# A change to a kernel

A Trainium2 kernel in Tile. Each change is traced through the code before it is run; then its result is given, and at the end why.

## The inputs

From the reference program:

~~~python
D_MODEL = 1024
BATCH = 1
SEQ = 512
DEPTH = 2
MLA_HEADS = 8
MLA_NOPE_DIM = 128
MLA_ROPE_DIM = 64
MLA_V_DIM = 128
MLA_Q_RANK = 384
MLA_KV_RANK = 256
ROPE_THETA = 10000.0
SWA_Q_HEADS = 16
SWA_KV_HEADS = 4
SWA_HEAD_DIM = 64
WINDOW = 128
REL_BUCKETS = 32
REL_MAX_DIST = 128
D_FF = 4 * D_MODEL
BLOCK = 128
LN_EPS = 1e-5
RMS_EPS = 1e-6
kernel_name = 'yoco_mla_swa_sink_t5_deepnorm'
_drawn_inputs = setup_inputs
def setup_inputs(seed: int = 0) -> dict:
    key = jax.random.key(seed)
    ks = jax.random.split(key, 20)
    n_a = DEPTH // 2
    n_b = DEPTH - n_a
    beta = (8 * DEPTH) ** -0.25
    f32 = jnp.float32
    def nrm(k, shape, fan_in, gain=1.0):
        return jax.random.normal(k, shape, f32) * (gain * fan_in ** -0.5)
    in_w = MLA_Q_RANK + MLA_KV_RANK + MLA_ROPE_DIM
    kv_k = nrm(ks[8], (D_MODEL, 1, SWA_KV_HEADS * SWA_HEAD_DIM), D_MODEL)
    kv_v = nrm(ks[9], (D_MODEL, 1, SWA_KV_HEADS * SWA_HEAD_DIM), D_MODEL, beta)
    return {
        'x': jax.random.normal(ks[0], (BATCH, SEQ, D_MODEL), f32),
        'mla_w_in': nrm(ks[1], (n_a, D_MODEL, in_w), D_MODEL),
        'mla_g_q': 1.0 + 0.05 * jax.random.normal(ks[2], (n_a, MLA_Q_RANK), f32),
        'mla_g_kv': 1.0 + 0.05 * jax.random.normal(ks[3], (n_a, MLA_KV_RANK), f32),
        'mla_w_uq': nrm(ks[4], (n_a, MLA_Q_RANK, MLA_HEADS, MLA_NOPE_DIM + MLA_ROPE_DIM), MLA_Q_RANK),
        'mla_w_uk': nrm(ks[5], (n_a, MLA_KV_RANK, MLA_HEADS, MLA_NOPE_DIM), MLA_KV_RANK),
        'mla_w_uv': nrm(ks[6], (n_a, MLA_KV_RANK, MLA_HEADS, MLA_V_DIM), MLA_KV_RANK, beta),
        'mla_w_o': nrm(ks[7], (n_a, MLA_HEADS * MLA_V_DIM, D_MODEL), MLA_HEADS * MLA_V_DIM, beta),
        'kv_w_shared': jnp.concatenate([kv_k, kv_v], axis=1).reshape(D_MODEL, 2 * SWA_KV_HEADS * SWA_HEAD_DIM),
        'swa_w_q': nrm(ks[10], (n_b, D_MODEL, SWA_Q_HEADS * SWA_HEAD_DIM), D_MODEL),
        'swa_sinks': 0.5 * jax.random.normal(ks[11], (n_b, SWA_Q_HEADS), f32),
        'swa_w_o': nrm(ks[12], (n_b, SWA_Q_HEADS * SWA_HEAD_DIM, D_MODEL), SWA_Q_HEADS * SWA_HEAD_DIM, beta),
        'rel_bias': 0.5 * jax.random.normal(ks[13], (REL_BUCKETS, SWA_Q_HEADS), f32),
        'mlp_w_up': nrm(ks[14], (DEPTH, D_MODEL, D_FF), D_MODEL),
        'mlp_w_down': nrm(ks[15], (DEPTH, D_FF, D_MODEL), D_FF, beta),
        'ln_mix_g': 1.0 + 0.05 * jax.random.normal(ks[16], (DEPTH, D_MODEL), f32),
        'ln_mix_b': 0.02 * jax.random.normal(ks[17], (DEPTH, D_MODEL), f32),
        'ln_mlp_g': 1.0 + 0.05 * jax.random.normal(ks[18], (DEPTH, D_MODEL), f32),
        'ln_mlp_b': 0.02 * jax.random.normal(ks[19], (DEPTH, D_MODEL), f32),
    }
def setup_inputs(seed=0):
    import zlib
    import numpy as np
    out = dict(_drawn_inputs(seed))
    spreads = {}
    factors = {'mla_g_q': 8.0, 'mla_g_kv': 8.0, 'mla_w_uk': 2.722, 'swa_sinks': 22.926, 'rel_bias': 4.223}
    for name, (base, spread) in spreads.items():
        noise = np.random.default_rng([zlib.crc32(name.encode()), seed]).standard_normal(out[name].shape)
        drawn = base * np.exp(spread * noise) if base else spread * noise
        out[name] = __import__('jax').numpy.asarray(drawn.astype(out[name].dtype))
    for name, factor in factors.items():
        out[name] = (out[name] * factor).astype(out[name].dtype)
    return out
~~~

## The kernel

This version passes the check below. Parts that the changes do not touch are left out, as marked.

~~~python
import math
from contextlib import ExitStack
import numpy as np
import concourse.bass as bass
from concourse import mybir
F32 = mybir.dt.float32
F32R = mybir.dt.float32r
AF = mybir.ActivationFunctionType
ALU = mybir.AluOpType
PSUM = bass.MemoryType.PSUM
DRAM = bass.MemoryType.DRAM
P = 128
D = 1024
S = 512
NT = S // P
KD = D // P
QR, KVR = 384, 256
H = 8
NOPE, ROPE = 128, 64
FF = 4096
NFF = 4
SQH, SKVH, SHD = 16, 4, 64
GRP = SQH // SKVH
ALPHA = math.sqrt(2.0)
MLA_SCALE = (NOPE + ROPE) ** -0.5
SWA_SCALE = SHD ** -0.5
NEG = -3.0e38
LN_EPS, RMS_EPS = 1e-5, 1e-6
BANDW = 384
POOL_O, POOL_SO = (0, 2), (0, 1, 2)
# ... lines 31 to 37 stand in the diff
def build(tc, nc, io, out):
    with ExitStack() as top:
        cp = top.enter_context(tc.tile_pool(name="cp", bufs=1))
        wp = top.enter_context(tc.tile_pool(name="wp", bufs=1))
        xp = top.enter_context(tc.tile_pool(name="xp", bufs=1))
        sp = top.enter_context(tc.tile_pool(name="sp", bufs=1))
        ps = top.enter_context(tc.tile_pool(name="ps", bufs=1, space=PSUM))
        dr = top.enter_context(tc.tile_pool(name="dr", bufs=1, space=DRAM))
        n_names = [0]
        lo, hi = slice(0, 64), slice(64, 128)
        def nm(s):
            n_names[0] += 1
            return f"{s}_{n_names[0]}"
        def bank(cols=512, tag="mm", bufs=6):
            return ps.tile([P, cols], F32, tag=tag, bufs=bufs, name=nm(tag), padded_shape=[P, 512])
        def tbank():
            return bank(512, "tr", 2)
        def f32(ap):
            return ap.bitcast(F32)
        def split(dst_h, dst_l, src, engine=None, keep=False):
            high = nc.scalar.activation(dst_h, src, AF.Copy)
            if keep:
                pe(high)
            low = (engine or nc.vector).tensor_sub(dst_l, src, f32(dst_h))
            if pinned[0] and engine in (None, nc.vector):
                pe(low)
            return high, low
        def behind(pair):
            both = ExitStack()
            for ins in pair or ():
# ... lines 68 to 71 left out
        pinned = [False]
        def pin(ins):
            if pinned[0]:
                pe(ins)
        def group(dst, pairs, first=True, last=True, **kw):
            for i, (st, mv) in enumerate(pairs):
                pe(nc.tensor.matmul(
                    dst, st, mv, start=first and i == 0, stop=last and i == len(pairs) - 1, **kw
                ))
        def three(sh, sl, mh, ml):
            return [(sh, mh), (sh, ml), (sl, mh)]
        stream, off_ring = [], []
        fetchers, at_hand, fetched = {}, {}, set()
        def tiles_of_weights(aside=None):
            if aside:
                return aside()
            wh = wp.tile([P, 1024], F32R, tag="wh", bufs=4, name=nm("wh"))
            wl = wp.tile([P, 1024], F32R, tag="wl", bufs=4, name=nm("wl"))
            return wh, wl
        def raw_tile():
            return wp.tile([P, 1024], F32, tag="raw", bufs=2, name=nm("raw"))
        def queue(name, ap, low=nc.vector):
            index = len(stream)
            def make(pieces=1, between=None):
                cols = ap.shape[-1]
                raw = at_hand.pop(index) if index in at_hand else raw_tile()
                wh, wl = tiles_of_weights()
                for j in range(pieces):
                    c = slice(j * cols // pieces, (j + 1) * cols // pieces)
                    if between:
                        between(j)
                    if index not in fetched:
                        pe(nc.sync.dma_start(raw[:, c], ap[:, c]))
                    split(wh[:, c], wl[:, c], raw[:, c], low)
                return wh, wl
            def fetch(raw):
                at_hand[index] = raw
                fetched.add(index)
                pe(nc.sync.dma_start(raw[:, : ap.shape[-1]], ap))
            fetchers[index] = fetch
            stream.append((name, make))
            off_ring.append(False)
        def aside_of(i):
            mp = mlp_pool[0]
            if i == 3:
                return [mp.tile([P, 1024], F32R, tag=tag, bufs=1, name=nm("w_" + tag)) for tag in ("a11", "a21")]
            tag, bufs = (("fac", 3), ("quada", 1), ("quadb", 1))[i]
# ... lines 119 to 125 stand in the diff
                    if (key, a) == ("U", "a"):
                        quads[a] = xp.tile([P, 4, 512], F32, tag="xt", bufs=8, name=nm("wq"))
                    elif (key, a) == ("U", "b"):
                        quads[a] = xtok.tile([P, 4, 512], F32, tag="gb", bufs=1, name=nm("wq"))
                    else:
                        quads[a] = mlp_pool[0].tile([P, 4, 512], F32, tag="quad" + a, bufs=1, name=nm("wq"))
                return quads[a][:, 2 * jp : 2 * jp + 2, :]
            def flat(ap):
# ... lines 134 to 141 stand in the diff
            def loaded(a, jp, at, *more, aside=None):
                pe(nc.sync.dma_start(half(a, jp), chunk(*at, jp)))
                return grown(a, jp, *more, aside=aside)
            def alone(jp, aside=None):
                raw = raw_tile()
                pe(nc.sync.dma_start(raw.rearrange("p (a b) -> p a b", a=2), chunk(1, 0, jp)))
                wh, wl = tiles_of_weights(aside)
                split(wh, wl, raw)
                return wh, wl
            of = {
# ... lines 152 to 158 stand in the diff
            }
            def add(n, asides=(None, None)):
                for jp, aside in enumerate(asides):
                    make = (lambda jp=jp, aside=aside: of[n](jp, aside)) if aside else (lambda jp=jp: of[n](jp))
                    stream.append((name, make))
                    off_ring.append(aside is not None)
            return add
        def steps_of():
            rows = [(-1, FIRST_STEPS)] + [(q, STEPS) for q in range(NFF - 2)] + [(NFF - 2, LAST_STEPS)]
            for q, row in rows:
                for x in row.split():
                    yield x[0], q + ("'" in x), int(x[-1])
        for kp in range(4):
            queue("w_kv", io["w_kv"][kp])
        for kp in range(4):
            queue("w_q", io["w_q"][kp])
        queue("w_uv", io["w_uv"][0])
        queue("w_h", io["w_h"][0])
        queue("w_qr", io["w_qr"][0], nc.gpsimd)
        queue("w_qr", io["w_qr"][1][:, 0:512], nc.gpsimd)
        for h in range(1, H):
            if h == 4:
                queue("w_uv", io["w_uv"][1])
            queue("w_h", io["w_h"][h], nc.gpsimd)
        for c in range(8):
            queue("w_o", io["w_o"][c], nc.gpsimd if c in POOL_O else nc.vector)
        holds = []
        def mlp_stream(l):
            holds.append(len(stream) + 1)
            def up(q):
                return lambda r, c, jp: io["up"][
                    l, q * 8 + 4 * c + 2 * jp : q * 8 + 4 * c + 2 * jp + 2, :, r * 512 : (r + 1) * 512
                ].rearrange("c p x -> p c x")
            def down(q):
                return lambda r, c, jp: io["down"][l, q * 8 + 4 * c + 2 * (1 - r) + jp].rearrange(
# ... lines 194 to 207 stand in the diff
        first_sq = len(stream)
        for m in range(8):
            queue("w_sq", io["w_sq"][m], nc.gpsimd if m else nc.vector)
            if m == 0:
                for half_ in range(2):
                    queue("w_v", io["w_v"][half_])
        for c in range(8):
            queue("w_so", io["w_so"][c], nc.gpsimd if c in POOL_SO else nc.vector)
        mlp_stream(1)
        ready = {}
        state = {"next": 0, "at": 0, "hold": 0}
        AHEAD = 4
        def prep(i, *pieces):
            name, make = stream[i]
            ready[i] = (name, *make(*pieces))
        def prepare(n):
            state["hold"] += n
            while state["next"] < state["hold"]:
                prep(state["next"])
                state["next"] += 1
        def weights(name):
            i = state["at"]
            state["at"] += 1
            while state["next"] < len(stream):
                on_ring = len([j for j in range(i, state["next"] + 1) if not off_ring[j]])
                if on_ring > AHEAD or state["next"] >= state["hold"] or (off_ring[state["next"]] and mlp_pool[0] is None):
                    break
                prep(state["next"])
                state["next"] += 1
            got, wh, wl = ready.pop(i)
            assert got == name
            return wh, wl
        def xt_pair():
            hs = [xp.tile([P, 4, S], F32R, tag="xt", bufs=8, name=nm("xth")) for _ in range(2)]
            ls = [xp.tile([P, 4, S], F32R, tag="xt", bufs=8, name=nm("xtl")) for _ in range(2)]
            return hs, ls
        class Feat:
            def __init__(self):
                self.hs, self.ls = xt_pair()
            def h(self, k, cols=slice(0, S)):
                return self.hs[k // 4][:, k % 4, cols]
            def l(self, k, cols=slice(0, S)):
                return self.ls[k // 4][:, k % 4, cols]
            def turn(self, t):
                turn_tokens(t, self)
        zeros = cp.tile([P, P + 512], F32R, name="zeros")
        nc.gpsimd.memset(f32(zeros), 0.0)
        b = bank()
        group(b, [(zeros[:, :P], zeros[:, P:])] * WARM)
        x0 = Feat()
        xraw = [xp.tile([P, 4, S], F32, tag="xt", bufs=8, name=nm("xraw")) for _ in range(2)]
        def load_x(k, n):
            at = k // 4, slice(k % 4, k % 4 + n)
            src = xraw[at[0]][:, at[1], :]
            pe(nc.sync.dma_start(src, io["xT"][:, k : k + n, :]))
            split(x0.hs[at[0]][:, at[1], :], x0.ls[at[0]][:, at[1], :], src)
        state["hold"] = len(stream)
        prep(0, 2, lambda j: load_x(j, 1))
        spare = [xp.tile([P, 2, 1024], F32, tag="xt", bufs=8, name=nm("spare")) for _ in range(2)]
# ... lines 267 to 273 left out
        state["next"] = 4
        ident = cp.tile([P, P], F32, name="ident")
        pe(nc.sync.dma_start(ident, io["ident"]))
        gq = cp.tile([P, 3], F32, name="gq")
        pe(nc.sync.dma_start(gq, io["g_q"]))
        gkv = cp.tile([P, 2], F32, name="gkv")
        pe(nc.sync.dma_start(gkv, io["g_kv"]))
        sink = cp.tile([P, SQH], F32, name="sink")
        pe(nc.sync.dma_start(sink, io["sinks"].partition_broadcast(P)))
        relb = cp.tile([33, SQH], F32, name="relb")
        nc.gpsimd.memset(relb[32:33, :], 1.0)
        small = nc.sync.dma_start(relb[0:32, :], io["rel"])
        pe(small)
        half = cp.tile([P, 1], F32, name="half")
        nc.gpsimd.memset(half, -0.5)
        sink8 = cp.tile([P, SQH], F32, name="sink8")
        nc.vector.tensor_scalar(sink8, sink, 8.0, None, ALU.mult)
        def rsqrt_of(v):
            r = sp.tile([P, 1], F32, tag="rs", bufs=8, name=nm("rs"))
            nc.gpsimd.tensor_tensor(r, v, half, ALU.pow)
            return r
        xs = [None] * NT
        def load_gb(g, b):
            gb = xtok.tile([P, 2, D], F32, tag="gb", bufs=1, name=nm("gb"))
            pe(nc.sync.dma_start(gb[:, 0, :], g.partition_broadcast(P)))
            pe(nc.sync.dma_start(gb[:, 1, :], b.partition_broadcast(P)))
            return gb
        def layer_norm(t, gb, dst):
            x = xs[t]
            mv = sp.tile([P, 2], F32, tag="mv", bufs=4, name=nm("mv"))
            pin(nc.vector.bn_aggr(mv, stats[t]))
            stats[t] = None
            v = sp.tile([P, 1], F32, tag="v", bufs=8, name=nm("v"))
            pin(nc.vector.tensor_scalar(v, mv[:, 1:2], LN_EPS, None, ALU.add))
            r = rsqrt_of(v)
            pin(nc.vector.scalar_tensor_tensor(x, x, mv[:, 0:1], gb[:, 0, :], ALU.subtract, ALU.mult))
            n = 2 if dst is None and t == NT - 1 else 1
            for i in range(n):
                c = slice(i * D // n, (i + 1) * D // n)
                pin(nc.vector.scalar_tensor_tensor(x[:, c], x[:, c], r, gb[:, 1, c], ALU.mult, ALU.add))
                if dst is None:
                    nc.sync.dma_start(out[t * P : (t + 1) * P, c], x[:, c])
        def turn_tokens(t, dst):
            tk = slice(t * P, (t + 1) * P)
            for n in range(2):
                pt = tbank().rearrange("p (a b) -> p a b", a=4)
                for a in range(4):
                    k = n * 4 + a
                    pe(nc.tensor.transpose(pt[:, a, :], xs[t][:, k * P : (k + 1) * P], ident))
# ... lines 323 to 326 left out
            def h(self, k, cols):
                return self.hs[k // 4][:, k % 4, cols]
            def l(self, k, cols):
                return self.ls[k // 4][:, k % 4, cols]
        class TokMajor:
# ... lines 332 to 334 left out
            def group(self, b, t, kp, w, cols=slice(0, 512)):
                tk = slice(t * P, (t + 1) * P)
                wh, wl = w
                for kk in range(2):
                    k, c = 2 * kp + kk, slice(kk * 512 + cols.start, kk * 512 + cols.stop)
                    group(b, three(self.src.h(k, tk), self.src.l(k, tk), wh[:, c], wl[:, c]), k == 0, k == 7)
# ... lines 341 to 349 left out
            def finish(self, gb=None, dst=None, early=None):
                for kp in range(4):
                    for t in range(NT):
                        if (t, kp) not in self.done:
                            self.part(t, kp)
                if gb is not None:
                    gb = gb()
                    ws = [weights(self.name) for _ in range(4)]
                    for t in range(NT):
                        n = 2 if dst is None and t == NT - 1 else 1
                        for i in range(n):
                            c = slice(i * 512 // n, (i + 1) * 512 // n)
                            b = bank(512 // n)
                            for kp in range(4):
                                self.group(b, t, kp, ws[kp], c)
                            pinned[0] = early
                            with tc.high_priority():
                                self.evac(t, slice(512 + c.start, 512 + c.stop), b)
                            pinned[0] = False
                        pinned[0] = early
                        with tc.high_priority():
                            layer_norm(t, gb, dst)
                        if early:
                            prepare(early[t])
                        pinned[0] = False
                        if dst is not None and t in (1, 2):
                            with tc.high_priority():
                                dst.turn(t - 1)
                else:
                    bs = [bank() for _ in range(NT)]
                    for kp in range(4):
                        w = weights(self.name)
                        for t in range(NT):
                            self.group(bs[t], t, kp, w)
                    for t in range(NT):
                        self.evac(t, slice(512, D), bs[t])
# ... lines 386 to 409 left out
        def count(t, c):
            n = 256 if t == NT - 1 else 512
            if stats[t] is None:
                stats[t] = sp.tile([P, D // n, 6], F32, tag="bn", bufs=4, name=nm("bn"), padded_shape=[P, 4, 6])
            for i in range(c.start // n, c.stop // n):
                pin(nc.vector.bn_stats(stats[t][:, i, :], xs[t][:, i * n : (i + 1) * n]))
        def add_scaled(t, c, b):
            pin(nc.vector.scalar_tensor_tensor(xs[t][:, c], xs[t][:, c], ALPHA, b, ALU.mult, ALU.add))
        def add_plain(t, c, b):
            nc.vector.tensor_add(xs[t][:, c], b, xs[t][:, c])
# ... lines 420 to 422 left out
        def add_last(t, c, b):
            add_plain(t, c, b)
            count(t, c)
        def feat_major(src, w, dst, cols=slice(0, S), ks=range(KD)):
            wh, wl = w
# ... lines 428 to 430 left out
        def begin(src, chunks):
            state["hold"] = len(stream)
            ws = [weights(name) for name, _ in chunks]
            for half_ in range(2):
                cols = slice(half_ * 256, half_ * 256 + 256)
                for i, (_, evac) in enumerate(chunks):
                    b = bank(256)
                    early = half_ == 0 and i == len(chunks) - 1
# ... lines 439 to 447 left out
        class Factors:
# ... lines 449 to 452 left out
            def sum(self, n, a11, a12, a21, a22):
                if n == 5:
                    self.a = self.scratch()
                    nc.vector.tensor_sub(self.a, a21, a22)
                    return self.a
                if n == 3:
                    nc.vector.tensor_sub(self.a, self.a, a11)
                    self.b = self.scratch()
                    nc.vector.tensor_add(self.b, a12, self.a)
                    return self.b
                if n == 7:
                    nc.vector.tensor_sub(self.b, a11, a21)
                    return self.b
                return {1: a11, 2: a12, 4: a22, 6: self.a if n == 6 else None}[n]
        class XFactors(Factors):
# ... lines 468 to 471 left out
            def part(self, n, p):
                at = {1: (0, 0), 2: (0, 1), 5: (1, 0), 3: (1, 1), 6: (2, 0), 7: (2, 1), 4: (3, p)}[n]
                tile = (at[0], p if n != 4 else 0)
                if tile not in self.tiles:
                    self.tiles[tile] = xp.tile([P, 2, 4, 256], F32R, tag="xt", bufs=8, name=nm(("xth", "xtl")[p]))
                return self.tiles[tile][:, at[1]]
            def turn(self, t):
                half_, tk = t // 2, slice(t % 2 * P, (t % 2 + 1) * P)
                if t % 2 == 0:
                    self.xf[half_] = self.mp.tile([P, 2, 4, 256], F32R, tag="fac", bufs=3, name=nm("xf"))
                pts = []
                for n in range(2):
                    pt = tbank().rearrange("p (a b) -> p a b", a=4)
                    pts.append(pt)
                    for a in range(4):
                        k = n * 4 + a
                        pe(nc.tensor.transpose(pt[:, a, :], xs[t][:, k * P : (k + 1) * P], ident))
                    if half_ == 0:
                        split(self.part(n + 1, 0)[:, :, tk], self.part(n + 1, 1)[:, :, tk], pt)
                    nc.scalar.activation(f32(self.xf[half_][:, n, :, tk]), pt, AF.Copy)
                if half_ == 1:
                    if t % 2 == 0:
                        self.a = self.scratch()
                    nc.vector.tensor_sub(self.a[:, :, tk], pts[0], f32(self.xf[1][:, 1, :, tk]))
                    split(self.part(5, 0)[:, :, tk], self.part(5, 1)[:, :, tk], self.a[:, :, tk], keep=True)
                if t == NT - 1:
                    state["hold"] = len(stream)
                    quarters = [f32(self.xf[i][:, n]) for i in range(2) for n in range(2)]
                    first = split(self.part(3, 0), self.part(3, 1), self.sum(3, *quarters))
                    with behind(first):
                        for n in (6, 7, 4):
                            split(self.part(n, 0), self.part(n, 1), self.sum(n, *quarters))
                    state["first"] = first
        def mlp(src, gb, dst, mp):
            u2 = [mp.tile([P, 512], F32, name=nm("u2")) for _ in range(2)]
            lows, highs = slice(0, 512), slice(512, D)
            own_bank = {1: 1, 2: 1, 5: 5, 7: 7, 4: 7, 6: 6}
            def take(t, c, b):
                nc.vector.tensor_sub(xs[t][:, c], xs[t][:, c], b)
            class Block:
                def __init__(self, q):
# ... lines 513 to 515 left out
                    self.down = Factors(mp)
                    self.fac = {}
                def bank(self, key, i):
                    if (key, i) not in self.banks:
                        self.banks[key, i] = tbank() if key == ("U", 6) else bank()
                    return self.banks[key, i]
# ... lines 522 to 525 left out
                def up(self, n):
                    w = [weights("up") for _ in range(2)]
                    key = {3: 3}.get(n) or own_bank[n]
                    for j in range(4):
                        b = self.bank(("U", key), j // 2)
                        wh, wl = w[j // 2]
                        for k in range(4):
                            c = slice(j % 2 * 512 + k * P, j % 2 * 512 + (k + 1) * P)
                            group(
                                b[:, j % 2 * 256 : j % 2 * 256 + 256],
                                three(wh[:, c], wl[:, c], src.part(n, 0)[:, k, :], src.part(n, 1)[:, k, :]),
                                n not in (2, 4) and k == 0 and j % 2 == 0, k == 3, skip_group_check=True,
# ... lines 538 to 540 left out
                        if (self.q, j) == (0, 1) and n in (1, 2):
                            with tc.high_priority():
                                src.turn(n + 1)
                def up_out(self, n, i):
                    pairs = slice(2 * i, 2 * i + 2)
                    of = lambda key: self.banks[("U", key), i].rearrange("p (a b) -> p a b", a=2)
                    done = None
                    if n == 1:
                        if i == 0:
                            self.u = self.down.scratch()
                        nc.scalar.activation(self.u[:, pairs], of(1), AF.Copy)
                    elif n == 2:
                        nc.scalar.activation(self.quarter("a12")[:, pairs], of(1), AF.Relu)
                        if i == 1:
                            nc.scalar.activation(self.g["a12"], self.g["a12"], AF.Square)
                    elif n == 6:
                        if i == 0:
                            self.v = self.down.scratch()
                        nc.vector.tensor_add(self.u[:, pairs], of(6), self.u[:, pairs])
                        nc.vector.tensor_sub(self.v[:, pairs], of(5), self.u[:, pairs])
                        done = "a11"
                        nc.vector.tensor_add(self.quarter(done)[:, pairs], of(3), self.v[:, pairs])
                    elif n == 7:
                        done = "a21"
                        nc.vector.tensor_sub(self.quarter(done)[:, pairs], self.v[:, pairs], of(7))
                    elif n == 4:
                        done = "a22"
                        nc.vector.tensor_add(self.quarter(done)[:, pairs], of(7), self.u[:, pairs])
# ... lines 569 to 583 stand in the diff
                    for t in range(2):
                        tk = slice(t * P, (t + 1) * P)
                        b = self.bank(("D", key), t)
                        for m in range(4):
                            wh, wl = w[m // 2]
                            c = slice(m % 2 * 512, (m % 2 + 1) * 512)
                            group(
                                b, three(f[:, 0, m, tk], f[:, 1, m, tk], wh[:, c], wl[:, c]),
                                n not in (2, 3, 4) and m == 0, m == 3, skip_group_check=True,
                            )
                        add = add_scaled if self.q == 0 else add_plain
                        if n == 1 and self.q == 0:
                            nc.vector.tensor_copy(u2[t], b)
                        elif n in (1, 6):
                            nc.vector.tensor_add(u2[t], b, u2[t])
                        elif n == 2:
                            add(t, lows, b)
                        elif n == 5:
                            add(2 + t, highs, b)
                        elif n == 3:
                            add(t, highs, b)
                        elif n == 7:
                            take(2 + t, highs, b)
                        elif n == 4:
                            add(2 + t, lows, b)
            blocks = [Block(q) for q in range(NFF)]
            steps = list(steps_of())
            at = {}
# ... lines 612 to 647 stand in the diff
            const = mp.tile([P, C_ALL], F32, name="const")
            with tc.issue_after(small.ins):
                nc.sync.dma_start(const, io["const"])
            cmask = const[:, C_MASK : C_MASK + 512]
            cos = const[:, C_COS : C_COS + 256].rearrange("p (t d) -> p t d", t=NT)
            sin = const[:, C_SIN : C_SIN + 256].rearrange("p (t d) -> p t d", t=NT)
            ckv_h = mp.tile([P, 2, S], F32R, name="ckv_h")
            ckv_l = mp.tile([P, 2, S], F32R, name="ckv_l")
            khh = mp.tile([P, S], F32R, name="khh")
            kll = mp.tile([P, S], F32R, name="kll")
            cq_h = mp.tile([P, 3, S], F32R, name="cq_h")
            cq_l = mp.tile([P, 3, S], F32R, name="cq_l")
            qrot = mp.tile([P, NT, 512], F32, name="qrot")
            def scratch():
                return mp.tile([P, 512], F32, tag="p", bufs=4, name=nm("p"))
            def normed(b, n):
# ... lines 664 to 667 left out
                nc.vector.tensor_scalar(v, ss, 1.0 / n, RMS_EPS, ALU.mult, ALU.add)
# ... lines 669 to 681 left out
            def rope(dst, src, t, n, other):
                s = src.rearrange("p (h d) -> p h d", h=n)
                d = dst.rearrange("p (h d) -> p h d", h=n)
# ... lines 685 to 690 left out
                nc.vector.tensor_add(dst, dst, other)
# ... lines 692 to 700 left out
            kvb = [bank(320) for _ in range(NT)]
            for kp in range(4):
                wh, wl = weights("w_kv")
                for t in range(NT):
                    tk = slice(t * P, (t + 1) * P)
                    for kk in range(2):
                        k, c = 2 * kp + kk, slice(kk * 320, (kk + 1) * 320)
                        group(kvb[t], three(x0.h(k, tk), x0.l(k, tk), wh[:, c], wl[:, c]), k == 0, k == 7)
            def bias_bands():
                ohot, es = qrot[:, 0, :], qrot[:, 1, :]
                with tc.issue_after(small.ins):
                    nc.sync.dma_start(ohot[:33, :BANDW], io["oh"])
                eb = bank()
# ... lines 714 to 720 left out
            for t in range(NT):
                with tc.high_priority():
                    kvn.append(normed(kvb[t], KVR))
                rot_key(t, kvb[t])
            ws = [weights("w_q") for _ in range(4)]
            qn = []
            qb = [None] * NT
            def query_latent(t, ks):
                tk = slice(t * P, (t + 1) * P)
                for k in ks:
                    wh, wl = ws[k // 2]
                    c = slice(k % 2 * QR, (k % 2 + 1) * QR)
                    group(qb[t], three(x0.h(k, tk), x0.l(k, tk), wh[:, c], wl[:, c]), k == 0, k == 7)
            for t in range(NT):
                if t != 1:
                    qb[t] = bank(QR)
                if t == 0:
                    qb[1] = bank(QR)
# ... lines 739 to 743 left out
                if t == 1:
                    with tc.high_priority():
                        normed_t(kvn, range(2), gkv, ckv_h, ckv_l)
                if t == 2:
                    with tc.high_priority():
                        for part, dst in ((0, khh), (1, kll)):
# ... lines 750 to 752 left out
                            nc.scalar.activation(dst, pt, AF.Copy)
                with tc.high_priority():
                    qn.append(normed(qb[t], QR))
            v_h, v_l = [], []
            def values_in():
                v_h.append(xp.tile([P, NT, S], F32R, tag="xt", bufs=8, name=nm("vh")))
                v_l.append(xp.tile([P, NT, S], F32R, tag="xt", bufs=8, name=nm("vl")))
            def values(w, t):
                wh, wl = w
                tk = slice(t * P, (t + 1) * P)
# ... lines 763 to 778 left out
            def head_queries(h):
                wh, wl = heads[h]["w"]
# ... lines 781 to 806 left out
            for t in range(NT):
                tk = slice(t * P, (t + 1) * P)
                b = bank()
                for r in range(3):
                    wh, wl = ws[r // 2]
# ... lines 812 to 815 left out
            oh = [xp.tile([P, 4, S], F32R, tag="xt", bufs=8, name=nm("oh")) for _ in range(2)]
            ol = [xp.tile([P, 4, S], F32R, tag="xt", bufs=8, name=nm("ol")) for _ in range(2)]
# ... lines 818 to 846 left out
            def turn(h, i):
                a = heads[h]
                if i == 0:
                    a["pt"] = [
                        mp.tile([P, NT, S], F32R, tag=f"pt{part}", bufs=2, name=nm("pt")) for part in range(2)
                    ]
                p = a["p", i]
                pt = tbank()
                for kb in range(i + 1):
                    pe(nc.tensor.transpose(pt[:, kb * P : (kb + 1) * P], p[:, kb * P : (kb + 1) * P], ident))
                c = slice(i * P, (i + 1) * P)
                pth, ptl = a["pt"]
                split(
                    pth[:, : i + 1, c], ptl[:, : i + 1, c], pt[:, : (i + 1) * P].rearrange("p (a b) -> p a b", b=P)
                )
# ... lines 862 to 896 left out
        xtok = top.enter_context(tc.tile_pool(name="xtok", bufs=1))
        for t in range(NT):
            xs[t] = xtok.tile([P, D], F32, tag="x", bufs=NT, name=nm("x"))
            pe(nc.sync.dma_start(xs[t], io["x"][t * P : (t + 1) * P, :]))
        gb = lambda: load_gb(io["ln_mix_g"][0], io["ln_mix_b"][0])
        x2 = Feat()
        with tc.tile_pool(name="mlp0", bufs=1) as mp:
# ... lines 904 to 909 left out
        with tc.tile_pool(name="swa", bufs=1) as mp:
# ... lines 911 to 920 left out
            def values(t):
                if t == 0:
                    wv.extend(weights("w_v") for _ in range(2))
                tk = slice(t * P, (t + 1) * P)
                b = bank(256)
                for k in range(KD):
                    wh, wl = wv[k // 4]
# ... lines 928 to 930 left out
            oh = [xp.tile([P, 4, S], F32R, tag="xt", bufs=8, name=nm("oh")) for _ in range(2)]
            ol = [xp.tile([P, 4, S], F32R, tag="xt", bufs=8, name=nm("ol")) for _ in range(2)]
# ... lines 933 to 996 left out
            def turn(h, _):
                p = ps_of[h]
                pth = mp.tile([P, NT, 256], F32R, tag="pth", bufs=2, name=nm("pth"))
                ptl = mp.tile([P, NT, 256], F32R, tag="ptl", bufs=2, name=nm("ptl"))
                for k2 in range(2):
                    pt = tbank().rearrange("p (a b) -> p a b", a=2)
                    for a in range(2):
                        kb = 2 * k2 + a
                        pe(nc.tensor.transpose(pt[:, a, 0:P], p[:, kb, P:256], ident))
                        if kb + 1 < NT:
                            pe(nc.tensor.transpose(pt[:, a, P:256], p[:, kb + 1, 0:P], ident))
                    if k2 == 0:
                        split(pth[:, 0:2, :], ptl[:, 0:2, :], pt)
                    else:
                        flat = lambda z: z.rearrange("p a b -> p (a b)")
                        c = slice(512, 512 + 384)
                        split(flat(pth)[:, c], flat(ptl)[:, c], flat(pt)[:, 0:384])
                pts[h] = pth, ptl
            ob = [None] * 8
            def mix(h):
# ... lines 1017 to 1029 left out
                low = mp.tile([64, S], F32, tag="low", bufs=2, name=nm("low"))
# ... lines 1031 to 1054 left out
        gb = lambda: load_gb(io["ln_mix_g"][1], io["ln_mix_b"][1])
        with tc.tile_pool(name="mlp1", bufs=1) as mp:
# ... lines 1057 to 1061 left out
def _const_block():
# ... lines 1063 to 1065 left out
    half = ROPE // 2
# ... lines 1067 to 1097 left out
def kernel(**inputs):
# ... lines 1099 to 1112 left out
    up, down = a["mlp_w_up"], a["mlp_w_down"]
# ... lines 1114 to 1146 left out
    arrays, io = {}, {}
    for name, v in host.items():
        v = np.ascontiguousarray(v)
        arrays[f"in_{name}"] = v
        io[name] = nc.dram_tensor(f"in_{name}", v.shape, F32, kind="ExternalInput").ap()
# ... lines 1152 to 1156 left out
~~~

## The check

Each version is built for the chip and then run in the instruction-level simulator with its race detector on. The run must end, and the outputs must be finite and agree with the reference within bounds. A version can fail by a data race, a semaphore race, a deadlock, NaN or inf, wrong values, a read of memory that it has not written, or a refusal by the build. The simulator fills memory that was never written with NaN and refuses most reads of bytes that still belong to an earlier tile. Tile gives a tile its slot at its first write; tiles of one tag take their slots in the order in which the code first writes them, while other ready work may be reordered; a deadlock over slots is found when the kernel is built.

## Change 1, to the kernel above

~~~diff
--- before.py
+++ after.py
@@ -31,7 +31,7 @@
 WARM = 10
 ON_POOL = ("w_h", "w_o", "w_sq", "w_so")
 STEPS = "U'1 D5 U'2 D3 U'5 D6 D7 U'3 D4 U'6 U'7 U'4 D'1 D'2"
-FIRST_STEPS, LAST_STEPS = "U'1 U'2 U'5 U'3 U'6 U'7 U'4 D'1 D'2", "U'1 D5 U'2 D3 U'5 D6 D7 U'3 U'6 U'7 U'4 D4"
+FIRST_STEPS, LAST_STEPS = "U'1 U'2 U'5 U'3 U'6 U'7 U'4 D'1 D'2", STEPS + " D'5 D'3 D'6 D'7 D'4"
 AHEAD_S, AHEAD_B = 3, 2
 C_MASK, C_COS, C_SIN = 0, 512, 768
 C_ALL = 1024
@@ -119,7 +119,7 @@
             pair = mp.tile([P, 2, 1024], F32R, tag=tag, bufs=bufs, name=nm("w_" + tag))
             return pair[:, 0], pair[:, 1]
         mlp_pool = [None]
-        def queue_seven(name, key, chunk):
+        def queue_seven(name, key, chunk, last=False):
             quads = {}
             def half(a, jp):
                 if a not in quads:
@@ -134,8 +134,9 @@
                 return ap.rearrange("p a b -> p (a b)")
             def grown(a, jp, *more, aside=None):
                 wh, wl = tiles_of_weights(aside)
+                low = nc.gpsimd if last and jp else nc.vector
                 with behind(state.pop("first", None) if (key, a, jp) == ("U", "b", 1) else None):
-                    split(wh, wl, flat(half(a, jp)), keep=(a, bool(more)) == ("b", True) and key == "U")
+                    split(wh, wl, flat(half(a, jp)), low, keep=(a, bool(more)) == ("b", True) and key == "U")
                 if more:
                     nc.gpsimd.dma_start(half(a, jp), chunk(*more, jp), accum_op=ALU.add)
                 return wh, wl
@@ -152,7 +153,7 @@
                 1: lambda jp, aside=None: loaded("a", jp, (0, 0), 0, 1, aside=aside),
                 5: lambda jp: grown("a", jp, 1, 1),
                 6: lambda jp: grown("a", jp, 1, 0),
-                4: lambda jp: grown("a", jp),
+                4: lambda jp, aside=None: grown("a", jp, aside=aside),
                 2: alone,
                 3: lambda jp: loaded("b", jp, (1, 1), 0, 1),
                 7: lambda jp: grown("b", jp),
@@ -194,14 +195,17 @@
                     "p (a b) -> p a b", a=2
                 )
             add = {("U", q): queue_seven("up", "U", up(q)) for q in range(NFF)}
-            add |= {("D", q): queue_seven("down", "D", down(q)) for q in range(NFF - 1)}
+            add |= {("D", q): queue_seven("down", "D", down(q), q == NFF - 1) for q in range(NFF)}
+            def spare_pair():
+                pair = xp.tile([P, 2, 1024], F32R, tag="xt", bufs=8, name=nm("w_xt"))
+                return pair[:, 0], pair[:, 1]
             for i, (which, q, n) in enumerate(steps_of()):
                 if i < 2:
                     add[which, q](n, [lambda j=2 * i + jp: aside_of(j) for jp in range(2)])
+                elif (which, q, n) == ("D", NFF - 1, 4):
+                    add[which, q](n, [spare_pair] * 2)
                 else:
                     add[which, q](n)
-            for c in range(8):
-                queue("down", io["down"][l, (NFF - 1) * 8 + c])
         mlp_stream(0)
         for m in range(2):
             queue("w_k", io["w_k"][m])
@@ -569,15 +573,66 @@
                     if done and i == 1:
                         nc.scalar.activation(self.g[done], self.g[done], AF.Relu)
                         nc.scalar.activation(self.g[done], self.g[done], AF.Square)
-                def factor(self, n, quad=False):
-                    if quad:
-                        f = mp.tile([P, 2, 4, 256], F32R, tag="quada", bufs=1, name=nm("fac"))
-                    else:
-                        f = mp.tile([P, 2, 4, 256], F32R, tag="fac", bufs=3, name=nm("fac"))
+                def factor(self, n):
+                    f = mp.tile([P, 2, 4, 256], F32R, tag="fac", bufs=3, name=nm("fac"))
                     g = [self.g.get(a) for a in ("a11", "a12", "a21", "a22")]
-                    split(f[:, 0], f[:, 1], g[2] if n == 0 else self.down.sum(n, *g))
+                    split(f[:, 0], f[:, 1], self.down.sum(n, *g))
                     self.fac[n] = f
+                def products(self, n, f, w, t, b, cols=slice(0, 512), first=True):
+                    tk = slice(t * P, (t + 1) * P)
+                    for m in range(4):
+                        wh, wl = w[m // 2]
+                        c = slice(m % 2 * 512 + cols.start, m % 2 * 512 + cols.stop)
+                        group(
+                            b, three(f[:, 0, m, tk], f[:, 1, m, tk], wh[:, c], wl[:, c]),
+                            first and m == 0, m == 3, skip_group_check=True,
+                        )
+                def down_last(self, n):
+                    if n == 7:
+                        for t in range(2):
+                            self.last_pair(t)
+                        return
+                    w = [weights("down") for _ in range(2)]
+                    f = self.fac.pop(n)
+                    key = {3: 5}.get(n) or own_bank[n]
+                    for t in range(2):
+                        b = self.bank(("D", key), t)
+                        self.products(n, f, w, t, b, first=n not in (2, 3))
+                        if n == 1:
+                            nc.vector.tensor_add(u2[t], b, u2[t])
+                            nc.gpsimd.tensor_sub(xs[2 + t][:, highs], xs[2 + t][:, highs], u2[t])
+                            nc.gpsimd.tensor_sub(xs[t][:, highs], xs[t][:, highs], u2[t])
+                            nc.gpsimd.tensor_add(xs[2 + t][:, lows], xs[2 + t][:, lows], u2[t])
+                        elif n == 2:
+                            add_last(t, lows, b)
+                        elif n == 5:
+                            add_plain(2 + t, highs, b)
+                        elif n == 3:
+                            add_plain(t, highs, b)
+                        elif n == 6:
+                            whole(t, lambda: (take(t, highs, b), count(t, highs)))
+                            take(2 + t, highs, b)
+                            add_plain(2 + t, lows, b)
+                def last_pair(self, t):
+                    if t == 0:
+                        self.w74 = [[weights("down") for _ in range(2)] for _ in range(2)]
+                    b = bank()
+                    self.products(7, self.fac[7], self.w74[0], t, b)
+                    take(2 + t, highs, b)
+                    count(2 + t, highs)
+                    add_plain(2 + t, lows, b)
+                    n = 2 if dst is None and t == 1 else 1
+                    for i in range(n):
+                        c = slice(i * 512 // n, (i + 1) * 512 // n)
+                        b = bank(512 // n)
+                        self.products(4, self.fac[4], self.w74[1], t, b, c)
+                        if i < n - 1:
+                            add_last(2 + t, c, b)
+                    whole(2 + t, lambda: add_last(2 + t, c, b))
                 def down_(self, n):
+                    if self.q == NFF - 1:
+                        self.down_last(n)
+                        return
                     w = [weights("down") for _ in range(2)]
                     f = self.fac.pop(n)
                     key = {3: 5}.get(n) or own_bank[n]
@@ -612,36 +667,32 @@
             for i, (which, q, n) in enumerate(steps):
                 if which == "D":
                     i_q = steps.index(("U", q, {1: 6, 2: 2}.get(n, 4)))
-                    i_last = steps.index(("U", q + 1, {2: 2, 3: 2}.get(n, 6))) - 1
+                    i_last = len(steps) if q == NFF - 1 else steps.index(("U", q + 1, {2: 2, 3: 2}.get(n, 6))) - 1
                     at.setdefault(max(min(i - 2, i_last), i_q), []).append((q, n))
+            early = dst and (0, 0, 0, 1)
+            gbs = []
+            def whole(t, evac):
+                if not gbs:
+                    gbs.append(gb())
+                pinned[0] = early
+                with tc.high_priority():
+                    evac()
+                    layer_norm(t, gbs[0], dst)
+                if early:
+                    prepare(early[t])
+                pinned[0] = False
+                if dst is not None and t in (1, 2):
+                    with tc.high_priority():
+                        dst.turn(t - 1)
             for i, (which, q, n) in enumerate(steps):
+                if (which, q, n) == ("D", NFF - 1, 7) and dst is not None:
+                    state["hold"] = first_sq
                 if which == "U":
                     blocks[q].up(n)
-                else:
+                elif (q, n) != (NFF - 1, 4):
                     blocks[q].down_(n)
-                    if (q, n) == (NFF - 2, 6):
-                        for t in range(2):
-                            take(t, highs, u2[t])
-                            take(2 + t, highs, u2[t])
-                            add_plain(2 + t, lows, u2[t])
                 for q_, n_ in sorted(at.get(i, ()), key=lambda x: [y[2] for y in steps if y[0] == "D" and y[1] == x[0]].index(x[1])):
                     blocks[q_].factor(n_)
-            b = blocks[NFF - 1]
-            b.factor(2)
-            b.factor(1)
-            b.factor(4)
-            b.factor(0, True)
-            class Hidden:
-                def h(self, k, cols):
-                    return self.of(0, k, cols)
-                def l(self, k, cols):
-                    return self.of(1, k, cols)
-                def of(self, p, k, cols):
-                    n = ((2, 1), (4, 0))[cols.start // 256][k // 4]
-                    return b.fac[n][:, p, k % 4, cols.start % 256 : cols.start % 256 + P]
-            if dst is not None:
-                state["hold"] = first_sq
-            TokMajor(Hidden(), add_last, "down").finish(gb, dst, dst and (0, 0, 0, 1))
         ed = dr.tile([SQH, BANDW], F32, name="ed")
         band = dr.tile([SQH, P, 256], F32, name="band")
         with tc.tile_pool(name="mla", bufs=1) as mp:
~~~

### Trace

1. The hunks in order.
   - Constants: `LAST_STEPS` becomes `STEPS + " D'5 D'3 D'6 D'7 D'4"`.
   - `queue_seven` takes `last`. `grown` picks Pool for the low split when `last and jp`. `4` takes an aside.
   - Stream: a seven-product `down` queue replaces the eight plain tiles of block 3. D4 of block 3 uses two `xt` tiles.
   - `factor` loses `quad`. `products`, `down_last` and `last_pair` are new (tags `fac` and `mm`, tiles `u2`, `xs`, `stats`).
   - Schedule: `i_last` is `len(steps)` for block 3. `whole` does evacuation, layer norm, `prepare` and `turn`. `hold = first_sq` moves to the step `("D", 3, 7)`. The `TokMajor` finish and the `u2` fold at (2, 6) are gone.

2. Is the algebra right? Write X = A21-A22.
   - Products by `sum` and the weight lambdas: P1=A11·B11, P2=A12·B21, P5=X(B11+B12), P3=(A12+X-A11)B22, P6=(X-A11)(B11+B12+B22), P7=(A11-A21)(B22+B12), P4=A22·(all four).
   - c12 = P5+P3-P1-P6 = A11B12+A12B22.
   - c22 = P5-P7-P1-P6 = A21B12+A22B22.
   - c21 = P7+P4+P1+P6 = A21B11+A22B21.
   - Block 3 folds `u2` after adding its own P1. At that point `u2` holds P1 of all blocks and P6 of blocks 0 to 2, since D2_6 is step 42 and D3_1 is step 49. P6 of block 3 goes straight into the three quarters. Signs agree.

3. Does `down(3)` index the same bytes as the old queue? `Hidden` gave k 0..3 to a12 and k 4..7 to a11. The chunk index is 4c+2(1-r)+jp, so r=1 comes first in each column half. That is the same layout.

4. Factor timing, with the steps numbered 0 to 55: U3_6=46, U3_7=47, U3_4=48, D3_1=49, D3_2=50, D3_5=51, D3_3=52, D3_6=53, D3_7=54, D3_4=55.
   - Factors are made after steps 47, 48, 49, 50, 51, 52 and 53, for 1, 2, 5, 3, 6, 7 and 4.
   - `last_pair` runs at 54 and finds `fac[7]` and `fac[4]`. At most two or three `fac` tiles are live, and `bufs=3`.
   - Step 55 is skipped by `elif (q, n) != (NFF - 1, 4)`. Its weights are taken in `w74`, and the stream order 7,7,4,4 matches.

5. PSUM flags: `first=n not in (2, 3)` lets D2 add onto D1 and D3 onto D5. D6, D7 and D4 start fresh, and D4 has its own `bank()`. For t=1 without `dst`, the two 256-column groups use separate banks. The new Pool operations touch `xs` and `u2` only. Both are SBUF, so the rule that GpSimd cannot reach PSUM (the Trainium skill, PSUM page) is kept.

6. Statistics: t=0 and 1 count lows at D2 and highs at D6. t=2 counts highs at 7 and lows at 4. t=3 counts in 256-column pieces. All pieces are in before `bn_aggr`.

7. `spare_pair`: 2·1024·4 = 8192 bytes, the size of the other `xt` tiles. `XFactors` has seven tiles and the U quad a makes eight. All are last read by U3_4, so the two slots come free before D3_4's split is needed. No cycle arises from this pair in itself.

8. What does `prepare` do inside `whole`? In layer 0 `early = (0, 0, 0, 1)`. At step 53, t=0, `down_last(6)` calls `whole(0, ...)`, then `prepare(early[0])`:
   `state["hold"] += n` with n=0, then `while state["next"] < state["hold"]: prep(...)`.
   The question is the value of `hold` at step 53.
   - `XFactors.turn` at t=3 sets `state["hold"] = len(stream)`. It is called from `up` for block 0, n=2, by `src.turn(n + 1)`.
   - The next printed assignment is `state["hold"] = first_sq`, guarded by `(which, q, n) == ("D", NFF - 1, 7)`, which is step 54.
   - The old code set `first_sq` before `finish`, so its first `prepare(0)` was bounded. Here two calls, t=0 and t=1 of D6, precede the bound. Lines 538 to 540 are left out and could only matter by touching `hold`; no printed line lowers it.

9. Follow that loop. At D3_6's two `weights` calls, `next` has moved past D3_7 and D3_4, and on the second call past `w_k` 0, since three ring entries plus one fit `AHEAD`. `prepare(0)` then has no ring test. It preps `w_k` 1, all `w_sq`, `w_v`, `w_so`, and the whole MLP stream of layer 1, all during layer norm of t=0 in layer 0.
   - The off-ring asides do not stop it, because the `mlp_pool[0] is None` test is in `weights` only. They take tiles of the layer 0 pool.
   - Python does not fail in the loop on the lines shown. `ready[i]` simply fills.

10. Slots. `wh` and `wl` have four each. Prepared entries need a slot freed by matmuls of earlier entries, which is possible only while those matmuls do not depend on something behind the preps.
    - Layer 1's `("U", "b")` quad is `xtok.tile(..., tag="gb", bufs=1)`, first written during this flood. `load_gb` of layer 1's mix norm uses the same tag and is written later in code, so its slot waits for the quad's release.
    - The quad is released after its last splits (products 3 and 7 of layer 1's U0). The splits of product 7 need `wh`/`wl` slots freed by layer 1's earlier up matmuls.
    - Those matmuls read layer 1's `XFactors`, made from `xs` after the mix layer norm. That norm needs the `gb` loaded by `load_gb`.
    - The circle closes: `gb` slot, quad release, up matmuls, layer norm, `gb` slot. Tags are first written in code order, so reordering other work cannot break it.

11. A second bind: the loads go through `pe(...)`, whose body is left out. If it chains to the tensor order, the flood of loads also stands before D3_6's second token pair and D3_7. The finding does not need it. The layer 0 pool also closes while layer 1's weights sit in it, and its release waits for their readers, which is another wait of the same kind.

12. Remaining place: layer 1's `mlp` has `dst=None`, so its `early` is None, and `prepare` and `pinned` stay off in its `whole`. The fault is in layer 0 alone.

13. Weighing: the arithmetic, flags, factors and bank use hold up. The unbounded `prepare(0)` at D3_6 is certain on every schedule and leaves slot waits that cannot be met, which the build should find. A less likely form is a builder complaint about tiles of a closed pool. The forecast is a deadlock over slots.

Verdict before the run: it deadlocks (chance of passing: 6 in 100).

### Result

The version deadlocked.

~~~text
DeadlockException: Deadlock detected!
Tile wh_834_5044 (needed by I-5047, InstActivation from kernel.py::58) is waiting for a slot of tag 'wh' of pool 'wp' (bufs=4); all of that tag's slots are held by wh_815_4961, wh_818_4995, wh_823_5006, wh_831_5038.
Tile raw_839_5055 (needed by I-5058, InstDMACopy from kernel.py::104) is waiting for a slot of tag 'raw' of pool 'wp' (bufs=2); all of that tag's slots are held by raw_833_5043, raw_836_5049.
If the tiles on a line above must be live at the same time, raise bufs= for their tag or give some of them another tag.
  line 1204, in kernel: with _tile.TileContext(nc, schedule_with_timeline_sim=True) as tc:
~~~

## Trying a fix

Steps 8 and 9 found it: `prepare(0)` after D3_6 still sees `hold = len(stream)`. By naming order, `wh_834` and `raw_833` are `w_sq` 0, `raw_839` `w_v` 1, `wh_815` and `wh_818` D3_7's pair. A zero count must prepare nothing.

~~~diff
--- before.py
+++ after.py
@@ -679,5 +679,5 @@
                     evac()
                     layer_norm(t, gbs[0], dst)
-                if early:
+                if early and early[t]:
                     prepare(early[t])
                 pinned[0] = False
~~~

D3_6 then leaves only `w_k` 0 prepared ahead. At D3_7 `hold` is `first_sq`, `weights` adds `w_k` 1 and stops: four `wh` tiles for four slots. `prepare(1)` for t=3 adds `w_sq` 0 after the last products of D3_7, so its slot can come free. Likely risks are the unprinted body of `pe` with pinned evacuations, and a fault in D3's new work that the deadlock hid; the traced counts favour a pass. Chance of passing: 77 in 100.

The patched version passed the check.

The run confirms that the build and simulation pass without `prepare(0)`; it was not run on a chip. The tile names follow from the printed code: after `wh_823` and its `wl` tile of `w_k` 0 come five names, the bank of D3_6, the `gb` tile and the three tiles of `layer_norm` for t=0. Then `prepare(0)` makes `raw_830` and `wh_831` of `w_k` 1, and `raw_833` and `wh_834` of `w_sq` 0. "D3_6 then leaves only `w_k` 0 prepared ahead" is false: D3_7's and D3_4's pairs are prepared too. The patch cures the fault and gives up no intended overlap. `finish` keeps an unguarded `prepare(early[t])`, safe where `hold` is bounded first.

## Why change 1 failed

The rule, from the code of `prepare`: a count of 0 still prepares up to `hold`, with no `AHEAD` test. A slot must be freed by work that does not wait for the tiles still asking. The old order set `first_sq` before `finish`, so the bound stood before the first `prepare`. What holds back the matmuls that would free the `wh` slots stays unproven, since the body of `pe` is left out.

On a chip. The build stops while the instructions are being ordered, so no program exists and nothing reaches a chip.

The trace in hindsight. Steps 8 and 9 decided it, and they hold. Step 10's circle through the `gb` tag is unconfirmed: the message names slots of pool `wp` only.

Step 11's link through `pe` rests on a left-out body. The message counts against its part on D3_6's second token pair: the four `wh` slots are held by D3_7's pair and `w_k` 0 and 1, so D3_6's own pair had been released, after all its matmuls. The part on D3_7 stays open, and so does the remark that the finding does not need the link.

Step 5's sentence that the new Pool operations touch `xs` and `u2` only is false: `grown` also puts a low split on Pool when `last and jp`. That split reads and writes SBUF tiles too, so the conclusion of step 5 stands.

The pass of the patched version settles the doubts over algebra, flags and `spare_pair` for the simulator.

To carry over. When evacuation or prefetch calls move earlier in a software pipeline, check the value of every bound they read at the new call site. A prefetch with argument 0 still does everything below the bound. It is harmless when nothing is left below the bound, or when the slots that it asks for are freed by work that does not wait for it.
